# A change to a kernel

A Trainium2 kernel in Tile. Each change is traced through the code before it is run; then its result is given, and at the end why.

## The inputs

From the reference program:

~~~python
D_MODEL = 1024
BATCH = 1
SEQ = 1024
DEPTH = 2
PLE_DIM = 256
N_EVEN = (DEPTH + 1) // 2
N_ODD = DEPTH // 2
S5_WIDTH = D_MODEL // 2
S5_GROUP = 16
S5_GROUPS = S5_WIDTH // S5_GROUP
S5_STATE = 64
SB_HEAD_DIM = 64
SB_HEADS = (D_MODEL // 2) // SB_HEAD_DIM
SB_WIDTH = SB_HEADS * SB_HEAD_DIM
MIX_WIDTH = S5_WIDTH + SB_WIDTH
IN_WIDTH = S5_WIDTH + 3 * SB_WIDTH
Q_BLOCK = 128
POOL_WINDOWS = (2, 4, 8, 16)
POOL_GROUP = D_MODEL // len(POOL_WINDOWS)
D_FF = 4 * D_MODEL
EPS = 1e-6
DT_MIN = 1e-3
DT_MAX = 1e-1
kernel_name = "hybrid_s5_stickbreak_pool_trunk"
_first_inputs = setup_inputs
_narrow_inputs = setup_inputs
~~~

The reference program's inputs, by name, type and shape:

~~~text
x: float32 [1, 1024, 1024]
p: float32 [2, 1, 1024, 256]
ln_mix_even: float32 [1, 1024]
w_in_even: float32 [1, 1024, 2048]
s5_lambda_re: float32 [1, 32, 64]
s5_lambda_im: float32 [1, 32, 64]
s5_log_dt: float32 [1, 32]
s5_b_re: float32 [1, 32, 64, 16]
s5_b_im: float32 [1, 32, 64, 16]
s5_c_re: float32 [1, 32, 16, 64]
s5_c_im: float32 [1, 32, 16, 64]
s5_d: float32 [1, 512]
s5_w_glu: float32 [1, 512, 512]
sb_q_gain: float32 [1, 64]
sb_k_gain: float32 [1, 64]
w_out_even: float32 [1, 1024, 1024]
ln_mix_odd: float32 [1, 1024]
pool_w: float32 [1, 4, 256, 256]
pool_scale: float32 [1, 1024]
ln_mlp: float32 [2, 1024]
w_mlp_up: float32 [2, 1024, 4096]
w_mlp_down: float32 [2, 4096, 1024]
ln_ple: float32 [2, 1024]
w_ple_gate: float32 [2, 1024, 1024]
w_ple_up: float32 [2, 256, 1024]
~~~

## The kernel

This version passes the check below. Parts that the changes do not touch are left out, as marked.

~~~python
import itertools
import math
from contextlib import ExitStack
import numpy as np
import concourse.bass as bass
import concourse.tile as tile
from concourse import mybir
from concourse.masks import make_identity
F32 = mybir.dt.float32
F32R = mybir.dt.float32r
BF16 = mybir.dt.bfloat16
I32 = mybir.dt.int32
AF = mybir.ActivationFunctionType
ALU = mybir.AluOpType
PSUM = bass.MemoryType.PSUM
P = 128
SEQ = 1024
HT = 512
EPS = 1e-6
LN2_HI = 0.693359375
LN2_LO = -2.12194440e-4
PIO2_1 = 1.5703125
PIO2_2 = 4.837512969970703125e-4
PIO2_3 = 7.549789948768648e-8
MAGIC = 12582912.0
NEG = -1.0e30
CST, CST_N = {}, 0
# ... lines 28 to 30 left out
GAIN_N = 62
G_EVEN, G_ODD, G_POOL, G_MLP, G_PLE = 0, 8, 16, (24, 32), (40, 48)
class Kern:
    def __init__(self, ctx, tc, A):
        self.tc, self.nc, self.A = tc, tc.nc, A
        self.sb = ctx.enter_context(tc.tile_pool(name="sb", bufs=1))
        self.hi = ctx.enter_context(tc.tile_pool(name="hi", bufs=1))
        self.ps = ctx.enter_context(tc.tile_pool(name="ps", bufs=1, space=PSUM))
        self.bufs = dict(t2=3, acc=2, u=26, at=8, wq=4, r0=1, r1=1, wr=2, wh=8, mm=2, z=2, b=2, av=1, st=1)
        self.n = 0
    def t(self, shape, tag, dt=F32, name=None, bufs=None):
        self.n += 1
        if bufs is None:
            bufs = self.bufs.get(tag, 1)
        pool = self.sb if tag in ("u", "at", "wh") else self.hi
        return pool.tile(shape, dt, tag=tag, name=f"{name or tag}_{self.n}", bufs=bufs)
    def u(self, shape, name, dt=F32):
        return self.t(shape, "u", dt, name)
    def a(self, shape, name, dt=F32):
        return self.t(shape, "at", dt, name)
    def p(self, shape, tag, dt=F32):
        self.n += 1
        return self.ps.tile(shape, dt, tag=tag, name=f"{tag}_{self.n}", bufs=self.bufs[tag])
    def const(self, shape, name, dt=F32):
        return self.hi.tile(shape, dt, tag="c_" + name, name=name, bufs=1)
    def consts(self):
        nc, A, v = self.nc, self.A, self.nc.vector
# ... lines 58 to 76 left out
    def s5_block(self):
        self.blk = [[self.t([P, 1024], "wh", name="s5blk"), 0] for _ in range(4)]
    def s5t(self, shape, dt=F32):
        n = int(np.prod(shape[1:]))
        b = next(b for b in self.blk if b[1] + n <= 1024)
        ap = b[0][0:shape[0], b[1]:b[1] + n]
        b[1] += n
        if dt != F32:
            ap = ap.bitcast(dt)
        if len(shape) > 2:
            names = "abcd"[:len(shape) - 1]
            ap = ap.rearrange(f"p ({' '.join(names)}) -> p {' '.join(names)}", **dict(zip(names, shape[1:])))
        return ap
    def s5_small(self, name):
        if name not in self.small:
            self.small[name] = self.s5t([P, 16])
        return self.small[name]
# ... lines 94 to 113 left out
        k, r, r2, ps, pc, m, m1 = (self.s5_small(f"sc{i}") for i in range(7))
# ... lines 115 to 145 left out
    def s5_params(self):
        nc, A = self.nc, self.A
# ... lines 148 to 166 left out
        S = self.s5_small
# ... lines 168 to 178 left out
        AR, AI = AR2[:, :, 0, :], AI2[:, :, 0, :]
# ... lines 180 to 276 left out
        for lo in (0, 4):
# ... lines 278 to 285 left out
    def s5_pass(self, gt):
# ... lines 287 to 289 left out
        Y = self.Y[gt]
# ... lines 291 to 318 left out
        M = self.a([P, 8, P], "M")
# ... lines 320 to 325 left out
        VT = self.t([P, 8, P], "wq", name="VT")
# ... lines 327 to 341 left out
        U = self.a([P, 8, P], "U")
        for hb in range(2):
            pt = self.p([P, 4, P], "z")
            for i in range(4):
                nc.tensor.transpose(pt[:, i], uT[:, 4 * hb + i].rearrange("p r h -> p (r h)"), self.ident)
            nc.scalar.copy(out=U[:, 4 * hb:4 * hb + 4], in_=pt)
        yield
        co, si = tab[:, 0], tab[:, 1]
        V = []
        for ri in range(2):
            pv = self.p([P, 4, P], "z")
            for gl in range(8):
                m, g2 = gl // 2, gl % 2
                nc.tensor.matmul(pv[64 * g2:64 * g2 + 64, m], VT[:, 2 * m + ri, 64 * g2:64 * g2 + 64], U[:, gl],
                                 start=True, stop=True)
            V.append(pv)
        yield
        tt = lambda e, o, a, b, op: e.tensor_tensor(out=o, in0=a, in1=b, op=op)
        W, S = (self.t([P, 2, 4, P], "wq", name=nm) for nm in "WS")
        for ri in range(2):
# ... lines 362 to 365 left out
            for m in range(4):
                v.tensor_tensor_scan(out=S[:, ri, m], data0=self.mag8[:, 4 * gt + m:4 * gt + m + 1].to_broadcast([P, P]),
                                     data1=a[:, m], initial=0.0, op0=ALU.mult, op1=ALU.add)
            yield
        X = self.a([P, 2, 4, P], "X")
# ... lines 371 to 379 left out
        py = [self.p([P, 4, P], "z") for _ in range(2)]
# ... lines 381 to 390 left out
            nc.scalar.copy(out=yT[:, :, g2::2, :].rearrange("p t g h -> p g t h"),
                           in_=py[g2].rearrange("p g (t h) -> p g t h", h=16))
        yield
        for hb in range(2):
            pt = self.p([P, 4, P], "z")
            for i in range(4):
                nc.tensor.transpose(pt[:, i], yT[:, 4 * hb + i].rearrange("p g h -> p (g h)"), self.ident)
            self.last_y = nc.scalar.copy(out=Y[:, 4 * hb:4 * hb + 4, :], in_=pt)
        yield
    def split(self, src, hi, lo, hi_eng="a", lo_eng="v"):
        nc = self.nc
        if hi_eng == "a":
            nc.scalar.copy(out=hi, in_=src)
        else:
            nc.vector.tensor_copy(out=hi, in_=src)
        e = nc.vector if lo_eng == "v" else nc.gpsimd
        e.tensor_tensor(out=lo, in0=src, in1=hi.bitcast(F32), op=ALU.subtract)
    def act(self, K, name, tag="u"):
        out = []
        for k in range(0, K, 2):
            tg = tag if isinstance(tag, str) else tag[k // 2]
            hi, lo = (self.t([P, 2, HT], tg, F32R, name + e) for e in "hl")
            out += [(hi[:, i, :], lo[:, i, :]) for i in range(2)]
        return out
    def wload(self, src, K, tags=("wr", "wh"), hi_eng="a"):
        raw = self.t([P, 1024], tags[0], name="wr")
        hi, lo = (self.t([P, 1024], tags[1], F32R, name="w") for _ in range(2))
        self.nc.sync.dma_start(out=raw, in_=src)
        self.split(raw, hi, lo, hi_eng)
        return tuple(t.rearrange("p (k n) -> p k n", k=K) for t in (hi, lo))
    def gemm(self, ps, w, m, x, first=True, last=True, turn=0, going=False):
        K = len(x)
        cs = slice(m * P, (m + 1) * P)
        for n in range(K):
            k = (n + turn) % K
            (wh, wl), (xh, xl) = (w[0][:, k, cs], w[1][:, k, cs]), x[k]
            for i, (a, b) in enumerate(((wh, xh), (wl, xh), (wh, xl))):
                self.nc.tensor.matmul(ps, a, b, start=(first and n == 0 and i == 0),
                                      stop=(last and n == K - 1 and i == 2), skip_group_check=going)
    def gemm_wide(self, ps, w, x):
        for k in range(8):
            xh, xl = x[k]
            for i in range(3):
                for p, (wh, wl) in zip(ps, w):
                    a, b = ((wh, xh), (wl, xh), (wh, xl))[i]
                    self.nc.tensor.matmul(p, a[:, k], b, start=(k == 0 and i == 0), stop=(k == 7 and i == 2))
    def norm_add(self, hf, x, add_eng):
        nc = self.nc
        if self.acc[hf] is None:
            self.acc[hf] = self.t([P, HT], "acc")
            nc.scalar.activation(out=self.acc[hf], in_=x, func=AF.Square)
        else:
            sq = self.t([P, HT], "t2", name="sq")
            nc.scalar.activation(out=sq, in_=x, func=AF.Square)
            e = nc.vector if add_eng == "v" else nc.gpsimd
            e.tensor_tensor(out=self.acc[hf], in0=self.acc[hf], in1=sq, op=ALU.add)
    def rsqrt(self, ps, n, out):
        nc, v = self.nc, self.nc.vector
        a = self.t([P, HT], "t2", name="ra")
        nc.scalar.activation(out=a, in_=ps, func=AF.Ln, bias=self.eps, scale=1.0 / n)
        nc.scalar.activation(out=out, in_=a, func=AF.Exp, scale=-0.5)
        nc.scalar.activation(out=a, in_=out, func=AF.Square)
        v.scalar_tensor_tensor(out=a, in0=ps, scalar=n * EPS, in1=a, op0=ALU.add, op1=ALU.mult)
        v.tensor_scalar(out=a, in0=a, scalar1=-0.5 / n, scalar2=1.5, op0=ALU.mult, op1=ALU.add)
        v.tensor_tensor(out=out, in0=out, in1=a, op=ALU.mult)
    def norm_end(self, hf):
        ps = self.p([P, HT], "st")
        self.nc.tensor.matmul(ps, self.ones, self.acc[hf], start=True, stop=True)
        self.r[hf] = self.t([P, HT], f"r{hf}")
        self.rsqrt(ps, 1024.0, self.r[hf])
    def order(self, ins, after):
        if after is not None:
            self.tc.add_manual_dep(ins.ins, after.ins.name, mybir.DependencyInfo(
                mybir.DependencyClass.NoSync, mybir.DependencyReason.DATA), reason="order")
    def gained(self, x, gcol, hi, lo):
        g = self.gain[:, gcol:gcol + 1]
        self.nc.scalar.activation(out=hi, in_=x, func=AF.Copy, scale=g)
        self.nc.vector.scalar_tensor_tensor(out=lo, in0=x, scalar=g, in1=hi.bitcast(F32), op0=ALU.mult, op1=ALU.subtract)
    def plain(self, hf, k, x, out):
        if self.open[hf] % 8 == 0:
            self.acc[hf] = None
        self.open[hf] += 1
        g = self.gain[:, G_PLE[1] + k:G_PLE[1] + k + 1]
        self.nc.scalar.activation(out=out, in_=x, func=AF.Copy, scale=g)
        self.norm_add(hf, x, "v")
    def final(self, hf, k, x, gcol, add_eng="v", tag="u"):
        if self.open[hf] % 8 == 0:
            self.acc[hf], self.xg[hf] = None, self.act(8, "xg", tag)
        self.open[hf] += 1
        self.gained(x, gcol + k, *self.xg[hf][k])
        self.norm_add(hf, x, add_eng)
    def load_x(self, hf, after=None):
        x = []
        for k in range(0, 8, 2):
            t = self.u([P, 2, HT], "x")
            self.order(self.nc.sync.dma_start(out=t, in_=self.A["x"][hf][:, k:k + 2, :]), after)
            x += [t[:, 0, :], t[:, 1, :]]
        return x
    def proj_u(self):
        nc = self.nc
        self.gain = self.const([P, GAIN_N], "gain")
        nc.sync.dma_start(out=self.gain[:, 0:60], in_=self.A["gain"])
        x = [[self.u([P, 2, HT], "x") for _ in range(4)] for hf in range(2)]
        load = lambda hf, k: nc.sync.dma_start(out=x[hf][k], in_=self.A["x"][hf][:, 2 * k:2 * k + 2, :])
        w = [[self.t([P, 1024], tag, dt) for tag, dt in (("wr", F32), ("at", F32R), ("at", F32R))] for _ in range(2)]
        def wpart(i, b):
            raw, hi, lo = (t[:, b * HT:(b + 1) * HT] for t in w[i])
            nc.sync.dma_start(out=raw, in_=self.A["w_in"][i][:, b * HT:(b + 1) * HT])
            self.split(raw, hi, lo)
        for k in range(4):
            if k == 0:
# ... lines 502 to 506 left out
                continue
            load(0, k)
            for i in range(2):
                self.final(0, 2 * k + i, x[0][k][:, i, :], G_EVEN, "g")
        w = [tuple(t.rearrange("p (k n) -> p k n", k=8) for t in hl[1:]) for hl in w]
        for j in (2, 3):
            w.append(self.wload(self.A["w_in"][j], 8, ("wr", ("at", "wq")[j - 2])))
        self.consts()
        for k in range(4):
            load(1, k)
        ps = [self.p([P, HT], tag) for tag in "zzbb"]
        self.gemm_wide(ps[0:2], w[0:2], self.xg[0])
        self.norm_end(0)
        self.gemm_wide(ps[2:4], w[2:4], self.xg[0])
        for k in range(8):
            self.final(1, k, x[1][k // 2][:, k % 2, :], G_EVEN, "v")
        for j in range(4):
            self.put_u(0, j, ps[j])
        for j in range(4):
            ps = self.p([P, HT], "mm")
            self.gemm(ps, w[j], 0, self.xg[1])
            if j == 0:
                self.norm_end(1)
            self.put_u(1, j, ps)
            yield
    def proj(self, hf, m0, put, ws):
        for j in range(4):
            ps = self.p([P, HT], "mm")
            self.gemm(ps, next(ws), 0, self.xg[hf])
            put(hf, j, ps)
            yield
    def ahead(self, n, loads):
        ready = [load() for load in loads[:n]]
        for i in range(len(loads)):
            yield ready.pop(0)
            if i + n < len(loads):
                ready.append(loads[i + n]())
    def put_u(self, hf, j, ps):
        sp = lambda x: x.rearrange("p (c t) -> p c t", t=8)
        self.nc.vector.tensor_tensor(out=self.Y[j][:, :, 64 * hf:64 * hf + 64].rearrange("p t c -> p c t"),
                                     in0=sp(ps), in1=sp(self.r[hf]), op=ALU.mult)
    def qk_dst(self, which, hf, j):
        return (self.k if which else self.q)[hf][j // 2][:, j % 2, :]
    def put_qk(self, which, hf, j, ps):
        nc, v = self.nc, self.nc.vector
        if j == 0:
            self.sqs = []
# ... lines 554 to 556 left out
        nc.scalar.activation(out=sq, in_=d, func=AF.Square)
        self.sqs.append(sq)
        if j == 3:
            self.st = self.p([P, HT], "st")
            for i, sq in enumerate(self.sqs):
                nc.tensor.matmul(self.st[32 * i:32 * i + 32], self.sel, sq, start=True, stop=True)
        if j == 3:
# ... lines 564 to 566 left out
            nc.scalar.copy(out=hi, in_=r)
            v.scalar_tensor_tensor(out=r4, in0=hi.bitcast(F32), scalar=self.gain[:, 59:60], in1=r, op0=ALU.mult, op1=ALU.subtract)
            for i in range(4):
                pb = self.p([P, HT], "b")
# ... lines 571 to 573 left out
    def put_v(self, hf, j, ps):
        nc = self.nc
        t = self.t([P, HT], "t2", name="vT")
        nc.vector.tensor_tensor(out=t, in0=ps, in1=self.r[hf], op=ALU.mult)
        pt = self.p([P, 4, P], "b")
        for i in range(4):
            nc.tensor.transpose(pt[:, i], t[:, i * P:(i + 1) * P], self.ident)
        nc.scalar.copy(out=self.v[2 * hf + j // 2][:, :, j % 2 * P:j % 2 * P + P], in_=pt)
    def attention(self):
        nc, v = self.nc, self.nc.vector
        self.av = [[], []]
        units = [(hf, pair, i, hs) for hf in range(2) for pair in range(4) for i in range(4)
                 for hs in (((0, 1),), ((0,), (1,)))[hf]]
        state = {}
        banks = itertools.cycle("z"), itertools.cycle(("z", "z", "st"))
        def scores(new):
            hf, pair, i, _ = new[0]
            N = (4 * hf + i + 1) * P
            heads = []
            for unit in new:
                W = len(unit[3]) * N
# ... lines 595 to 613 left out
        def softplus(unit):
            zs, na, rz, N = state[unit]
            nc.scalar.activation(out=na, in_=na, func=AF.Exp)
            nc.scalar.activation(out=na, in_=na, func=AF.Ln, bias=1.0)
            for n in range(len(unit[3])):
                rev = slice((n + 1) * N - 1, n * N - 1 if n else None, -1)
                v.tensor_tensor_scan(out=rz[:, rev], data0=na[:, rev], data1=rz[:, rev], initial=0.0, op0=ALU.add, op1=ALU.add)
        def weights(unit):
            zs, na, rz, N = state[unit]
            v.tensor_tensor(out=zs, in0=zs, in1=rz, op=ALU.subtract)
            nc.scalar.activation(out=zs, in_=zs, func=AF.Exp)
        def turned(unit):
            zs, wT, _, N = state[unit]
            n_all = len(unit[3]) * N // P
            for k0 in range(0, n_all, 4):
                k1 = min(n_all, k0 + 4)
                pt = self.p([P, HT], "b")
                for kb in range(k0, k1):
                    nc.tensor.transpose(pt[:, (kb - k0) * P:(kb - k0 + 1) * P], zs[:, kb * P:(kb + 1) * P], self.ident)
                nc.scalar.copy(out=wT[:, k0 * P:k1 * P], in_=pt[:, 0:(k1 - k0) * P])
        def values(done):
            hf, pair, i, _ = done[0]
            nk = 4 * hf + i + 1
# ... lines 637 to 641 left out
            for kb in range(nk):
                for o in range(2):
                    cs = slice(pair % 2 * P + o * 64, pair % 2 * P + o * 64 + 64)
                    w, at = (wT[0], o * nk + kb) if len(wT) == 1 else (wT[o], kb)
                    nc.tensor.matmul(self.avp[64 * o:64 * o + 64, i * P:(i + 1) * P], self.v[kb // 4 * 2 + pair // 2][:, kb % 4, cs],
                                     w[:, at * P:(at + 1) * P], start=(kb == 0), stop=(kb == nk - 1))
            if i == 3:
                self.split(self.avp, *self.av[hf][pair])
        for n in range(len(units) + 4):
            back = lambda lag: units[n - lag] if 0 <= n - lag < len(units) else (None, None, None, None)
            if back(4)[0] == 0:
                values([back(4)])
# ... lines 654 to 668 left out
    def glu(self):
# ... lines 670 to 675 left out
        yield
        w = [self.wload(self.A["w_glu"][i], 4) for i in range(2)]
        sp = lambda x: x.rearrange("p (t c) -> p t c", t=8)
        e = [self.u([P, 8, P], "e") for _ in range(4)]
        for hf in range(2):
# ... lines 681 to 684 left out
            for m in range(4):
                ps = self.p([P, HT], "mm")
                self.gemm(ps, w[m // 2], m % 2, Yp)
                nc.scalar.activation(out=e[m][:, :, cs], in_=sp(ps), func=AF.Exp, scale=-1.0)
                if hf == 1:
                    nc.scalar.activation(out=e[m], in_=e[m], func=AF.Ln, bias=1.0)
                    nc.scalar.activation(out=e[m], in_=e[m], func=AF.Exp, scale=-1.0)
                    nc.vector.tensor_tensor(out=self.Y[m], in0=self.Y[m], in1=e[m], op=ALU.mult)
                yield
    def out_s5(self, hf, h, last=False):
        mix = self.act(4, "mix")
        for m in range(4):
            nat = lambda x: x.rearrange("p (c t) -> p t c", t=8)
            self.split(self.Y[m][:, :, 64 * hf:64 * hf + 64], *(nat(x) for x in mix[m]))
        yield from self.w_out(0, hf, mix, h, last)
    def w_out(self, part, hf, mix, h, last=False, tag="wh"):
        for n in range(8):
            if n % 2 == 0:
                w = self.wload(self.A["w_out"][4 * part + n // 2], 4, ("wr", tag))
            ps = self.p([P, HT], "mm")
            self.gemm(ps, w, n % 2, mix)
            self.nc.vector.tensor_tensor(out=h[n], in0=h[n], in1=ps, op=ALU.add)
            if last:
                self.final(hf, n, h[n], G_MLP[0], "v")
            yield
    def mlp(self, i, f, halves, h, tag="at"):
        nc, v = self.nc, self.nc.vector
        load = lambda m: self.wload(self.A["w_up"][i, 4 * f + m], 8)
        n_up = 2 if tag == "wh" else 4
        up = [load(m) for m in range(n_up)]
        hid = {}
        for hf in halves:
            x = self.xg[hf]
            hid[hf] = self.act(4, "hid", tag)
            for m in range(4):
                ps = self.p([P, HT], "mm")
                self.gemm(ps, up[m], 0, x)
                if self.r[hf] is None:
                    self.norm_end(hf)
                hi, lo = hid[hf][m]
                t = self.t([P, HT], "t2", name="relu")
                v.scalar_tensor_tensor(out=t, in0=ps, scalar=0.0, in1=self.r[hf], op0=ALU.max, op1=ALU.mult)
                nc.scalar.activation(out=hi, in_=t, func=AF.Square)
                nc.scalar.activation(out=t, in_=t, func=AF.Square)
                v.tensor_tensor(out=lo, in0=t, in1=hi.bitcast(F32), op=ALU.subtract)
                if m + n_up < 4:
                    up.append(load(m + n_up))
                yield
        dn = None
        for hf in halves:
            for m in range(8):
                ps = self.p([P, HT], "mm")
                if m % 2 == 0:
                    dn = self.wload(self.A["w_down"][i, 4 * f + m // 2], 4)
                self.gemm(ps, dn, m % 2, hid[hf])
                v.tensor_tensor(out=h[hf][m], in0=h[hf][m], in1=ps, op=ALU.add)
                yield
    def order7(self, i, f, nm, h, xq):
        A, H = self.A, {}
        up, down = {}, {}
        for a in range(2):
            for b in range(2):
                if nm == 2:
                    up[a, b] = [A["w_up"][i, 4 * f + 2 * a + b]]
                    down[a, b] = [A["w_down"][i, 4 * f + 2 * b + a]]
                else:
                    up[a, b] = [A["w_up"][i, 4 * f + 4 * a + 2 * b + j] for j in range(2)]
                    down[a, b] = [A["w_down"][i, 4 * f + 4 * b + 2 * j + a] for j in range(2)]
        H = {}
        U = dict(order=(1, 2, 5, 6, 7, 3, 4), src=up, K=4, T=nm, prep=self.prep_x, X=xq, put=self.put_up, H=H, nm=nm)
        D = dict(order=(1, 5, 6, 7, 3, 4, 2), src=down, K=nm, T=4, prep=self.prep_h, H=H, put=self.put_down, h=h, nm=nm)
        return [U, D]
    TAGS7 = {(0, 0): "wq", (0, 1): "u", (1, 0): "wq", (1, 1): "wr"}
    def load7(self, ph, *quads):
        q = ph.setdefault("q", {})
        for ab in quads:
            q[ab] = []
            for src in ph["src"][ab]:
                t = self.t([P, 1024], self.TAGS7[ab], name="q7")
                self.nc.sync.dma_start(out=t, in_=src)
                q[ab].append(t)
    def wsplit7(self, raws):
        out = []
        for x in raws:
            hi, lo = (self.t([P, 1024], "wh", F32R, name="w") for _ in range(2))
            self.split(x, hi, lo)
            out.append((hi, lo))
        return out
    def comb(self, o, a, b, op, eng="v"):
        (self.nc.vector if eng == "v" else self.nc.gpsimd).tensor_tensor(out=o, in0=a, in1=b, op=op)
    def prep_w(self, ph, n):
        q = ph["q"]
        q11, q12, q21, q22 = q[0, 0], q[0, 1], q[1, 0], q[1, 1]
        to, a, b, op = {5: (q21, q21, q22, ALU.add), 6: (q11, q21, q11, ALU.add), 7: (q21, q11, q22, ALU.subtract),
                        3: (q11, q11, q12, ALU.add)}.get(n, ((), (), (), None))
        for z in zip(to, a, b):
            self.comb(*z, op)
        return self.wsplit7({1: q11, 2: q12, 5: q21, 6: q11, 7: q21, 3: q11, 4: q22}[n])
# ... lines 783 to 795 left out
    def pair7(self, nm):
        return tuple(self.t([P, 2, HT], "at", F32R, nm + e) for e in "hl")
    def less(self, o, a, b):
        self.nc.vector.scalar_tensor_tensor(out=o, in0=a, scalar=-1.0, in1=b, op0=ALU.mult, op1=ALU.subtract)
    def prep_x(self, ph, n):
        x11, x21, x22, t2 = ph["X"]
# ... lines 802 to 814 left out
    def prep_x_gate(self, ph, n):
        x11, x21, x22, t2 = ph["X"]
        out = []
        for j in range(2):
            hi, lo = self.pair7("xs")
            if n in (1, 6, 2, 3):
                self.split({1: x11, 6: t2, 2: x21, 3: x22}[n][j], hi, lo)
            else:
                a, b = {5: (x22, t2), 7: (t2, x11), 4: (t2, x21)}[n]
                for e in range(2):
                    t = self.t([P, HT], "t2", name="xt")
                    self.comb(t, a[j][:, e, :], b[j][:, e, :], ALU.subtract)
                    self.split(t, hi[:, e, :], lo[:, e, :])
            out += [(hi[:, e, :], lo[:, e, :]) for e in range(2)]
        return out
    def prep_h(self, ph, n):
        H = ph["H"]
        h11, h12, h21, h22 = (H.get(ab) for ab in ((0, 0), (0, 1), (1, 0), (1, 1)))
        src = {1: h11, 5: h11, 6: h11, 2: h21, 7: h12, 3: h22, 4: h11}[n]
        out = []
        for j in range(ph["nm"] // 2):
            if n in (5, 7):
                a, b = {5: (h11, h12), 7: (h22, h12)}[n]
                self.comb(src[j], a[j], b[j], ALU.subtract)
            elif n in (6, 4):
                self.less(h11[j], h11[j], {6: h22, 4: h21}[n][j])
# ... lines 841 to 844 left out
    def put_up(self, ph, n, t, ps):
        nc, v = self.nc, self.nc.vector
        H = ph["H"]
        add = lambda x: v.tensor_tensor(out=x, in0=x, in1=ps, op=ALU.add)
        def tile(a, b):
            if t == 0 and (a, b) not in H:
                H[a, b] = [self.u([P, 2, HT], "H") for _ in range(ph["nm"] // 2)]
            return H[a, b][t // 2][:, t % 2, :]
        def end(x, src, sign):
            nc.scalar.activation(out=x, in_=src, func=AF.Relu, scale=sign)
            nc.scalar.activation(out=x, in_=x, func=AF.Square)
        if n == 1:
            nc.scalar.copy(out=tile(0, 0), in_=ps)
        elif n == 5:
            nc.scalar.copy(out=tile(1, 1), in_=ps)
        elif n == 6:
            nc.scalar.copy(out=tile(0, 1), in_=ps)
        elif n == 4:
            end(tile(1, 0), ps, -1.0)
        else:
            a, b, sign = {2: (0, 0, 1.0), 7: (1, 1, -1.0), 3: (0, 1, 1.0)}[n]
            x = tile(a, b)
            add(x)
            end(x, x, sign)
    def gate(self, ph, n, part, x, bank):
        nc, v = self.nc, self.nc.vector
        H = ph["H"]
        done = {6: (0, 1), 1: (0, 0), 7: (1, 1), 4: (1, 0)}.get(n)
        pu = {}
        def fetch():
            a, hf = done[0], 1 - done[1]
            for src, key, make in ((self.A["w_pu"][1, a], ("w", a), self.u), (self.A["p"][1, hf], ("p", hf), self.a)):
                if self.held.get(key[0], (None,))[0] != key:
                    raw = self.t([P, 1024], "wq", name="pl")
                    nc.sync.dma_start(out=raw, in_=src)
                    hi, lo = (make([P, 1024], "pl", F32R) for _ in range(2))
                    self.split(raw, hi, lo)
                    self.held[key[0]] = key, (hi, lo)
        def embed():
            w, e = (tuple(y.rearrange("p (k n) -> p k n", k=2) for y in self.held[key][1]) for key in "wp")
            for t in range(4):
                pu[t] = bank()
                self.gemm(pu[t], w, t, [tuple(y[:, k, :] for y in e) for k in range(2)])
        def tile(a, b, t):
            if (a, b) not in H:
                H[a, b] = [self.u([P, 2, HT], "H") for _ in range(2)]
            return H[a, b][t // 2][:, t % 2, :]
        def put(t, ps):
# ... lines 893 to 900 left out
            elif n == 6:
                to((1, 1), (1, 1))
                self.comb(tile(0, 1, t), tile(0, 1, t), tile(1, 1, t), ALU.add)
                to((1, 0), (1, 0))
            elif n == 7:
                to((1, 0), (1, 0))
                to((1, 1), (1, 1))
            if done:
                m, hf = 4 * done[0] + t, 1 - done[1]
                y, hk = tile(*done, t), ph["h"][hf][m]
                for cs in (slice(0, HT),) if (n, t) != (4, 3) else (slice(0, 256), slice(256, HT)):
                    tt = lambda o, a, b, op: v.tensor_tensor(out=o[:, cs], in0=a[:, cs], in1=b[:, cs], op=op)
                    if n == 4:
                        tt(y, y, ps, ALU.subtract)
                    tt(y, y, self.r[hf], ALU.mult)
                    nc.scalar.activation(out=y[:, cs], in_=y[:, cs], func=AF.Sigmoid)
                    tt(y, y, pu[t], ALU.mult)
                    if n == 4 and t < 3:
                        self.comb(hk, hk, y, ALU.add)
                    else:
                        tt(hk, hk, y, ALU.add)
                    nc.sync.dma_start(out=self.A["out"][m, :, hf * HT + cs.start:hf * HT + cs.stop], in_=hk[:, cs])
        if done:
            fetch()
        if n == 4:
            embed()
            for t in range(4):
                ps = bank()
                for k in range(4):
                    self.gemm(ps, part(k), t, [x[k]], k == 0, k == 3)
                put(t, ps)
            return
        ps = [bank() for _ in range(4)]
        for k in range(4):
            for t in range(4):
                self.gemm(ps[t], part(k), t, [x[k]], k == 0, k == 3)
        if n == 1:
            self.preload()
            for hf in (0, 1):
                self.norm_end(hf)
        if done:
            embed()
        for t in range(4):
            put(t, ps[t])
    def put_down(self, ph, n, t, ps):
        hA, hB = ph["h"]
        x, op = {1: (hB[t], ALU.add), 2: (hB[t], ALU.add), 5: (hA[4 + t], ALU.subtract), 6: (hA[t], ALU.add),
                 7: (hA[4 + t], ALU.subtract), 3: (hA[t], ALU.add), 4: (hB[4 + t], ALU.subtract)}[n]
        self.nc.vector.tensor_tensor(out=x, in0=x, in1=ps, op=op)
    BANKS7 = ("z", "z", "b", "b"), ("mm", "mm", "av", "st")
    FREE7 = {"up": {7: ((0, 0),), 3: ((1, 0), (0, 1)), 4: ((1, 1),)}, "down": {7: ((0, 0),), 3: ((1, 0),), 4: ((1, 1),), 2: ((0, 1),)}}
    def seven(self, phases, after=lambda ph, n: None):
        jobs = [(p, n) for p in range(len(phases)) for n in phases[p]["order"]]
        turn = itertools.count()
        chain = {}
        def prep(p, n):
            ph = phases[p]
            x = ph["prep"](ph, n)
            w = ph.get("prep_w", self.prep_w)(ph, n)
            if "gate" not in ph and p + 1 < len(phases):
                self.load7(phases[p + 1], *self.FREE7["up" if ph["order"][1] == 2 else "down"].get(n, ()))
            return w, x
        def banks(p, n, T):
            which = {1: 0, 6: 0, 7: 0, 4: 0, 5: 1, 3: 1, 2: 2}[n]
            if n in (1, 5, 2):
                tags = self.BANKS7[(p + min(which, 1)) % 2]
                chain[which] = [self.p([P, HT], tag) for tag in (tags[2:] if T == 2 and n == 2 else tags[:T])]
            return chain[which]
        ready = prep(*jobs[0])
        for at, (p, n) in enumerate(jobs):
            (w, x), ph = ready, phases[p]
            if at + 1 < len(jobs):
                ready = prep(*jobs[at + 1])
            kk = ph["K"] // len(w)
            views = [tuple(y.rearrange("p (k n) -> p k n", k=kk) for y in hl) for hl in w]
            part = lambda k: tuple(y[:, k % kk:k % kk + 1, :] for y in views[k // kk])
            if "gate" in ph:
                tags = sum(self.BANKS7, ())
                ph["gate"](ph, n, part, x, lambda: self.p([P, HT], tags[next(turn) % 8]))
            else:
                for t, ps in enumerate(banks(p, n, ph["T"])):
                    for k in range(ph["K"]):
                        self.gemm(ps, part(k), t, [x[k]], k == 0 and n in (1, 5, 2), k == ph["K"] - 1, going=True)
                    ph["put"](ph, n, t, ps)
            after(p, n)
            yield
    def mlp_rest(self, i, h, xq):
        hA, hB = h
        phases = self.phases
        for f, nm in ((1, 2), (4, 4), (6, 4)):
            phases += self.order7(i, f, nm, h, xq)
        def after(p, n):
            if p != mark:
# ... lines 994 to 1006 left out
        def last(n):
            if n not in (7, 3, 4, 2):
                return
            hf, k0, which = {7: (0, 4, 2), 3: (0, 0, 3), 4: (1, 4, 1), 2: (1, 0, 0)}[n]
            gx[which] = [self.u([P, 2, HT], "X") for _ in range(2)]
            for t in range(4):
                self.plain(hf, k0 + t, h[hf][k0 + t], gx[which][t // 2][:, t % 2, :])
            if n == 2:
                for a, b, c in zip(gx[3], gx[2], gx[0]):
                    self.comb(a, b, a, ALU.subtract)
                    self.comb(a, a, c, ALU.add)
        gx = [None] * 4
        mark = len(phases) - 1
        if i == 1:
            phases.append(dict(src={(a, b): [self.A["w_gate"][1, 4 * a + 2 * b + j] for j in range(2)]
                                    for a in range(2) for b in range(2)},
                               order=(3, 2, 1, 5, 6, 7, 4), K=4, T=4, prep=self.prep_x_gate, prep_w=self.prep_w_gate, X=gx, gate=self.gate, H={},
                               nm=4, h=h))
        yield from self.seven(phases, after)
    def raws(self, hf):
        x = []
        for k in range(0, 8, 2):
            t = self.u([P, 2, HT], "X")
            for e in range(2):
                hi, lo = self.xg[hf][k + e]
                self.comb(t[:, e, :], hi.bitcast(F32), lo.bitcast(F32), ALU.add)
            self.comb(t, t, self.r[hf].unsqueeze(1).to_broadcast([P, 2, HT]), ALU.mult)
            x.append(t)
        return x[:2], x[2:]
    def mlp_all(self, i, h):
        solo = self.mlp(i, 0, (1,), h)
        xq = []
        self.phases = self.order7(i, 2, 4, h, xq)
        self.load7(self.phases[0], (0, 0), (1, 0))
        x12, x22 = self.raws(0)
        self.load7(self.phases[0], (0, 1))
        run(steps(solo, 4))
        x11, x21 = self.raws(1)
        for a, b, c in zip(x12, x22, x11):
            self.comb(a, a, b, ALU.subtract)
            self.comb(a, a, c, ALU.subtract)
        xq += [x11, x21, x22, x12]
        run(steps(solo, 4))
        run(solo)
        self.load7(self.phases[0], (1, 1))
        run(self.mlp_rest(i, h, xq))
    def ple_load(self, i):
        load = lambda tag, src: (self.t([P, 1024], tag, name="pl"), src)
        self.early = [load("wq", self.A["p"][i, 0]), load("wq", self.A["w_pu"][i, 0]), load("wq", self.A["w_gate"][i, 0]),
                      load("wq", self.A["p"][i, 1])]
        for t, src in self.early:
            self.nc.sync.dma_start(out=t, in_=src)
    def ple_split(self):
        out = []
        for (raw, _), tag in zip(self.early, ("at", "wh", "wh", "at")):
            hi, lo = (self.t([P, 1024], tag, F32R, name="pl") for _ in range(2))
            self.split(raw, hi, lo)
            out.append((hi, lo))
        for hf in range(2):
            self.pt[hf] = [tuple(x[:, k * HT:(k + 1) * HT] for x in out[3 * hf]) for k in range(2)]
        v = lambda hl, K: tuple(t.rearrange("p (k n) -> p k n", k=K) for t in hl)
        self.early = v(out[1], 2), v(out[2], 8)
    def ple(self, i, halves, h):
        nc, v = self.nc, self.nc.vector
        A = self.A
        jobs = [(m, hf) for m in range(8) for hf in halves]
        early, self.early = self.early or (None, None), None
        wu = {0: early[0] or self.wload(A["w_pu"][i, 0], 2)}
        w = {0: early[1] or self.wload(A["w_gate"][i, 0], 8)}
        ups, depth, x = [], 4, list(self.xg)
        def up(at):
            if at < len(jobs):
                m, hf = jobs[at]
                if m // 4 not in wu:
                    wu[1] = self.wload(A["w_pu"][i, 1], 2)
                ups.append(self.p([P, HT], "zb"[at // 2 % 2]))
                self.gemm(ups[at], wu[m // 4], m % 4, self.pt[hf])
        for at in range(depth):
            up(at)
        for at, (m, hf) in enumerate(jobs):
            if m + 1 not in w and m < 7:
                w[m + 1] = self.wload(A["w_gate"][i, m + 1], 8)
            hk = h[hf][m]
            ps = self.p([P, HT], "mm")
            self.gemm(ps, w[m], 0, x[hf], turn=4)
            if self.r[hf] is None:
                self.preload()
                self.norm_end(hf)
            sg = self.t([P, HT], "t2", name="sg")
            v.tensor_tensor(out=sg, in0=ps, in1=self.r[hf], op=ALU.mult)
            self.last_act = nc.scalar.activation(out=sg, in_=sg, func=AF.Sigmoid)
            v.tensor_tensor(out=sg, in0=sg, in1=ups[at], op=ALU.mult)
            v.tensor_tensor(out=hk, in0=hk, in1=sg, op=ALU.add)
            up(at + depth)
            if i == 1:
                nc.sync.dma_start(out=A["out"][m, :, hf * HT:(hf + 1) * HT], in_=hk)
            else:
                self.final(hf, m, hk, G_ODD, "v", ("at", "at", "u", "u"))
            yield
        for hf in halves:
            self.r[hf] = None
    def pool(self, hf, h):
        nc, v, g = self.nc, self.nc.vector, self.nc.gpsimd
        xg = self.xg[hf]
        self.preload()
        add = lambda e, o, a, b: e.tensor_tensor(out=o, in0=a, in1=b, op=ALU.add)
        win = {}
        def start(m):
            gi = m // 2
            ps = self.p([P, HT], "av")
            if m % 4 == 0:
                self.pw = self.wload(self.A["pool_w"][m // 4], 4)
            wt = [t[:, 2 * (gi % 2):2 * (gi % 2) + 2] for t in self.pw]
            self.gemm(ps, wt, m % 2, xg[2 * gi:2 * gi + 2])
            if m == 0:
                self.norm_end(hf)
            z, nx = (self.t([P, 16 + HT], "wq", name=nm) for nm in ("pz", "win"))
            if hf == 0:
                g.memset(z[:, 0:16], 0.0)
            else:
                nc.scalar.copy(out=z[:, 0:16], in_=self.halo[:, m, :])
            v.scalar_tensor_tensor(out=z[:, 16:], in0=ps, scalar=self.gain[:, G_POOL + m:G_POOL + m + 1], in1=self.r[hf],
                                   op0=ALU.mult, op1=ALU.mult)
            if gi == 0:
                add(v, nx[:, 16:], z[:, 16:], z[:, 15:15 + HT])
            else:
                w = 2 << gi
                first = 0.0
                if hf == 1:
                    first = self.tail[:, m:m + 1]
                v.tensor_tensor_scan(out=nx[:, 16:], data0=z[:, 16:], data1=z[:, 16 - w:16 + HT - w], initial=first,
                                     op0=ALU.add, op1=ALU.subtract)
            if hf == 0:
                nc.scalar.copy(out=self.halo[:, m, :], in_=z[:, HT:])
                if gi:
                    nc.scalar.copy(out=self.tail[:, m:m + 1], in_=nx[:, 15 + HT:])
            v.tensor_tensor(out=h[m], in0=h[m], in1=z[:, 16:], op=ALU.subtract)
            win[m] = nx, z
        def finish(m):
            gi = m // 2
            cur, _ = win.pop(m)
            if hf == 0:
                v.tensor_tensor(out=cur[:, 16:32], in0=cur[:, 16:32], in1=self.corr[:, gi, :], op=ALU.mult)
            v.scalar_tensor_tensor(out=h[m], in0=cur[:, 16:], scalar=0.5 / (1 << gi), in1=h[m], op0=ALU.mult, op1=ALU.add)
            self.final(hf, m, h[m], G_MLP[1])
        start(0)
        for m in range(8):
            if m < 7:
                start(m + 1)
            finish(m)
            yield
        self.r[hf] = None
    def preload(self):
        load = lambda: self.nc.scalar.preload_act_table_set("natural_log_exp_and_others")
        if self.last_act is None:
            return load()
        with self.tc.issue_after(self.last_act.ins):
            load()
    def build(self):
        nc, v = self.nc, self.nc.vector
        self.acc, self.av, self.pair_end, self.last_act = {}, {}, {}, None
        self.open, self.held = [0, 0], {}
        self.xg, self.r, self.pt = [None, None], [None, None], [None, None]
        self.preload()
        self.Y = [self.u([P, 8, P], "Y") for _ in range(4)]
        s5 = chain(self.s5_params(), *(self.s5_pass(gt) for gt in range(4)))
        self.k, self.q, self.v = [[], []], [[], []], []
        ws = self.ahead(2, [lambda c=c: self.wload(self.A["w_in"][c], 8) for _ in range(2)
                            for c in (8, 9, 10, 11, 12, 13, 14, 15, 4, 5, 6, 7)])
        def kvq(hf):
            self.k[hf] = [self.u([P, 2, HT], "k") for _ in range(2)]
            yield from self.proj(hf, 8, lambda *a: self.put_qk(1, *a), ws)
            self.v += [self.u([P, 4, 2 * P], "v") for _ in range(2)]
            yield from self.proj(hf, 12, self.put_v, ws)
            self.q[hf] = [self.u([P, 2, HT], "q") for _ in range(2)]
            yield from self.proj(hf, 4, lambda *a: self.put_qk(0, *a), ws)
        att = self.attention()
        h = [None, None]
        kv = chain(self.proj_u(), kvq(0), kvq(1))
        weave(steps(kv, 20), s5, 2.6)
        run(s5)
        weave(kv, att, 4.05)
        self.r = [None, None]
        weave(self.glu(), att, 3.08)
        h[0] = self.load_x(0)
        run(steps(att, 3))
        weave(self.w_out(1, 0, self.av[0], h[0]), att, 2.6)
        h[1] = self.load_x(1)
        weave(self.out_s5(1, h[1]), att, 2.6)
        weave(self.out_s5(0, h[0], True), att, 2.6)
        solo = self.mlp(0, 0, (0,), h, "wh")
        weave(steps(solo, 4), att, 5.1)
        weave(steps(solo, 5), att, 2.6)
        run(att)
        run(self.w_out(1, 1, self.av[1], h[1], True, "wq"))
        run(solo)
        self.mlp_all(0, h)
        self.halo = self.ident.rearrange("p (m t) -> p m t", t=16)
        self.tail = self.identb.bitcast(F32)[:, 0:8]
        self.corr = self.maskb.bitcast(F32).rearrange("p (g t) -> p g t", t=16)
        nc.sync.dma_start(out=self.maskb.bitcast(F32), in_=self.A["corr"])
        run(self.ple(0, (0,), h))
        ple_b = self.ple(0, (1,), h)
        run(steps(ple_b, 1))
        pool = self.pool(0, h[0])
        weave(ple_b, pool, 1.5)
        run(pool)
        solo = self.mlp(1, 0, (0,), h, "at")
        run(steps(solo, 1))
        pool = self.pool(1, h[1])
        weave(solo, pool, 0.71)
        run(pool)
        self.mlp_all(1, h)
def chain(*gens):
    for gen in gens:
        yield from gen
def steps(gen, n):
    for _ in range(n):
        yield next(gen)
def run(gen):
    for _ in gen:
        pass
def weaving(main, bg, rate):
    due = 0.0
    for at in main:
        due += rate
        while due >= 1.0:
            next(bg, None)
            due -= 1.0
        yield at
def weave(main, bg, rate):
    run(weaving(main, bg, rate))
def _layout(inp):
    f = {k: np.asarray(a) for k, a in inp.items()}
    c = np.ascontiguousarray
    col = lambda a: a.reshape(-1, P).T
    A = {}
    def cols(w, n):
        k = w.shape[0] // P
        return c(w.reshape(k, P, -1, n).transpose(2, 1, 0, 3).reshape(-1, P, k * n))
# ... lines 1247 to 1251 left out
    blocks = lambda w, k, n: w.reshape(-1, k, P, w.shape[1] // n, n).transpose(3, 0, 2, 1, 4).reshape(-1, P, k * n)
    A["w_up"] = np.stack([np.concatenate([blocks(w[:, :512], 8, 128), blocks(w[:, 512:1024], 4, 256), blocks(w[:, 1024:], 2, 512)])
                          for w in f["w_mlp_up"]])
    A["w_down"] = np.stack([np.concatenate([cols(w[:512], 256)] + [cols(b, 512) for b in w[512:].reshape(14, 256, 1024)])
# ... lines 1256 to 1266 left out
    two = lambda a: np.concatenate([a, a])[:, None]
    A["gain"] = c(np.concatenate(
        [col(f["ln_mix_even"][0]), col(f["ln_mix_odd"][0]), col(f["pool_scale"][0]), col(f["ln_mlp"][0]), col(f["ln_mlp"][1]),
         col(f["ln_ple"][0]), col(f["ln_ple"][1]), two(f["sb_q_gain"][0]), two(f["sb_k_gain"][0]), np.full((P, 1), EPS, np.float32),
# ... lines 1271 to 1290 left out
def kernel(**inputs):
# ... lines 1292 to 1294 left out
    arrays, A = {}, {}
    for name, a in _layout(inputs).items():
        arrays["in_" + name] = a
        A[name] = nc.dram_tensor("in_" + name, a.shape, mybir.dt.from_np(a.dtype), kind="ExternalInput").ap()
    A["out"] = nc.dram_tensor("out_h", (8, P, SEQ), F32, kind="ExternalOutput").ap()
# ... lines 1300 to 1306 left out
~~~

## The check

Each version is built for the chip and then run in the instruction-level simulator with its race detector on. The run must end, and the outputs must be finite and agree with the reference within bounds. A version can fail by a data race, a semaphore race, a deadlock, NaN or inf, wrong values, a read of memory that it has not written, or a refusal by the build. The simulator fills memory that was never written with NaN and refuses most reads of bytes that still belong to an earlier tile. Tile gives a tile its slot at its first write; tiles of one tag take their slots in the order in which the code first writes them, while other ready work may be reordered; a deadlock over slots is found when the kernel is built.

## Change 1, to the kernel above

~~~diff
--- before.py
+++ after.py
@@ -406,10 +406,11 @@
         e = nc.vector if lo_eng == "v" else nc.gpsimd
         e.tensor_tensor(out=lo, in0=src, in1=hi.bitcast(F32), op=ALU.subtract)
     def act(self, K, name, tag="u"):
-        out = []
+        out, self.whole = [], []
         for k in range(0, K, 2):
             tg = tag if isinstance(tag, str) else tag[k // 2]
             hi, lo = (self.t([P, 2, HT], tg, F32R, name + e) for e in "hl")
+            self.whole.append((hi.bitcast(F32), lo.bitcast(F32)))
             out += [(hi[:, i, :], lo[:, i, :]) for i in range(2)]
         return out
     def wload(self, src, K, tags=("wr", "wh"), hi_eng="a"):
@@ -476,6 +477,7 @@
     def final(self, hf, k, x, gcol, add_eng="v", tag="u"):
         if self.open[hf] % 8 == 0:
             self.acc[hf], self.xg[hf] = None, self.act(8, "xg", tag)
+            self.xw[hf] = self.whole
         self.open[hf] += 1
         self.gained(x, gcol + k, *self.xg[hf][k])
         self.norm_add(hf, x, add_eng)
@@ -523,7 +525,7 @@
         for j in range(4):
             self.put_u(0, j, ps[j])
         for j in range(4):
-            ps = self.p([P, HT], "mm")
+            ps = self.p([P, HT], ("mm", "mm", "av", "z")[j])
             self.gemm(ps, w[j], 0, self.xg[1])
             if j == 0:
                 self.norm_end(1)
@@ -707,11 +709,11 @@
             if last:
                 self.final(hf, n, h[n], G_MLP[0], "v")
             yield
-    def mlp(self, i, f, halves, h, tag="at"):
+    def mlp(self, i, f, halves, h, tag="at", up=()):
         nc, v = self.nc, self.nc.vector
         load = lambda m: self.wload(self.A["w_up"][i, 4 * f + m], 8)
         n_up = 2 if tag == "wh" else 4
-        up = [load(m) for m in range(n_up)]
+        up = list(up) + [load(m) for m in range(len(up), n_up)]
         hid = {}
         for hf in halves:
             x = self.xg[hf]
@@ -869,9 +871,10 @@
     def gate(self, ph, n, part, x, bank):
         nc, v = self.nc, self.nc.vector
         H = ph["H"]
-        done = {6: (0, 1), 1: (0, 0), 7: (1, 1), 4: (1, 0)}.get(n)
+        quarters = {6: (0, 1), 1: (0, 0), 7: (1, 1), 4: (1, 0)}
+        done = quarters.get(n)
         pu = {}
-        def fetch():
+        def fetch(done):
             a, hf = done[0], 1 - done[1]
             for src, key, make in ((self.A["w_pu"][1, a], ("w", a), self.u), (self.A["p"][1, hf], ("p", hf), self.a)):
                 if self.held.get(key[0], (None,))[0] != key:
@@ -920,8 +923,8 @@
                     else:
                         tt(hk, hk, y, ALU.add)
                     nc.sync.dma_start(out=self.A["out"][m, :, hf * HT + cs.start:hf * HT + cs.stop], in_=hk[:, cs])
-        if done:
-            fetch()
+        if done or n == 2:
+            fetch(done or quarters[1])
         if n == 4:
             embed()
             for t in range(4):
@@ -1023,25 +1026,36 @@
                                order=(3, 2, 1, 5, 6, 7, 4), K=4, T=4, prep=self.prep_x_gate, prep_w=self.prep_w_gate, X=gx, gate=self.gate, H={},
                                nm=4, h=h))
         yield from self.seven(phases, after)
-    def raws(self, hf):
+    def joined(self, hf):
         x = []
-        for k in range(0, 8, 2):
-            t = self.u([P, 2, HT], "X")
-            for e in range(2):
-                hi, lo = self.xg[hf][k + e]
-                self.comb(t[:, e, :], hi.bitcast(F32), lo.bitcast(F32), ALU.add)
-            self.comb(t, t, self.r[hf].unsqueeze(1).to_broadcast([P, 2, HT]), ALU.mult)
-            x.append(t)
+        for hi, lo in self.xw[hf]:
+            self.comb(lo, hi, lo, ALU.add)
+            self.comb(lo, lo, self.r[hf].unsqueeze(1).to_broadcast([P, 2, HT]), ALU.mult)
+            x.append(lo)
         return x[:2], x[2:]
-    def mlp_all(self, i, h):
-        solo = self.mlp(i, 0, (1,), h)
-        xq = []
-        self.phases = self.order7(i, 2, 4, h, xq)
+    def normed(self, hf, h, gcol):
+        x = [self.u([P, 2, HT], "X") for _ in range(4)]
+        for k in range(8):
+            self.nc.vector.scalar_tensor_tensor(out=x[k // 2][:, k % 2, :], in0=h[k], scalar=self.gain[:, gcol + k:gcol + k + 1],
+                                                in1=self.r[hf], op0=ALU.mult, op1=ALU.mult)
+        return x[:2], x[2:]
+    def first_up(self, i):
+        return [self.wload(self.A["w_up"][i, m], 8) for m in range(2)]
+    def between(self, i, solo):
+        run(steps(solo, 1))
+        self.norm_end(1)
+        up = self.first_up(i)
+        run(solo)
+        return up
+    def mlp_all(self, i, h, up):
+        solo = self.mlp(i, 0, (1,), h, up=up)
+        self.phases = self.order7(i, 2, 4, h, xq := [])
         self.load7(self.phases[0], (0, 0), (1, 0))
-        x12, x22 = self.raws(0)
+        run(steps(solo, 2))
+        x12, x22 = self.joined(0)
         self.load7(self.phases[0], (0, 1))
-        run(steps(solo, 4))
-        x11, x21 = self.raws(1)
+        run(steps(solo, 2))
+        x11, x21 = self.normed(1, h[1], G_MLP[i])
         for a, b, c in zip(x12, x22, x11):
             self.comb(a, a, b, ALU.subtract)
             self.comb(a, a, c, ALU.subtract)
@@ -1166,7 +1180,7 @@
         nc, v = self.nc, self.nc.vector
         self.acc, self.av, self.pair_end, self.last_act = {}, {}, {}, None
         self.open, self.held = [0, 0], {}
-        self.xg, self.r, self.pt = [None, None], [None, None], [None, None]
+        self.xg, self.xw, self.r, self.pt = ([None, None] for _ in range(4))
         self.preload()
         self.Y = [self.u([P, 8, P], "Y") for _ in range(4)]
         s5 = chain(self.s5_params(), *(self.s5_pass(gt) for gt in range(4)))
@@ -1199,8 +1213,7 @@
         weave(steps(solo, 5), att, 2.6)
         run(att)
         run(self.w_out(1, 1, self.av[1], h[1], True, "wq"))
-        run(solo)
-        self.mlp_all(0, h)
+        self.mlp_all(0, h, self.between(0, solo))
         self.halo = self.ident.rearrange("p (m t) -> p m t", t=16)
         self.tail = self.identb.bitcast(F32)[:, 0:8]
         self.corr = self.maskb.bitcast(F32).rearrange("p (g t) -> p g t", t=16)
@@ -1214,9 +1227,9 @@
         solo = self.mlp(1, 0, (0,), h, "at")
         run(steps(solo, 1))
         pool = self.pool(1, h[1])
-        weave(solo, pool, 0.71)
+        weave(steps(solo, 7), pool, 1.2)
         run(pool)
-        self.mlp_all(1, h)
+        self.mlp_all(1, h, self.between(1, solo))
 def chain(*gens):
     for gen in gens:
         yield from gen
~~~

### Trace

1. The diff in order.
   - `act` records `self.whole`, the F32 views of each hi/lo pair. No new tile.
   - `final` stores that list in `self.xw[hf]`.
   - `proj_u`: the four second-half products take PSUM tags mm, mm, av, z instead of four mm.
   - `mlp` accepts preloaded `up` and loads only the rest (tags wr and wh).
   - `gate`: `fetch` takes the quarter as an argument and also runs at n == 2 (tags wq, u, at).
   - `raws` is replaced by `joined` (writes in place into the lo tiles) and `normed` (four new u tiles from h, gain and r).
   - `first_up` and `between` are new: one step of the old solo, `norm_end(1)`, two `w_up` loads (four wh tiles), then the rest of the old solo.
   - `mlp_all` takes `up` and interleaves 2 + 2 steps.
   - `build`: `xw` is added, both `mlp_all` calls go through `between`, and the pool weave covers seven solo steps at rate 1.2.

2. `act`/`final`. `hi.bitcast(F32)` is a view of a [P, 2, HT] tile of 4-byte elements. Is `self.whole` overwritten before it is kept? `self.xg[hf] = ..., self.act(8, ...)` is followed at once by `self.xw[hf] = self.whole`. Each hf keeps its own list of four pairs.

3. `proj_u` tags. At j = 2 the tag is av (one slot) and at j = 3 it is z (two slots). The earlier z tiles are ps[0] and ps[1], read by `put_u(0, j, ps[j])` for all j before this loop. Their last readers do not depend on j = 3, so the slot is freed. Each new product is read by `put_u(1, j, ps)`. The s5 generator also uses z, but these reads precede whatever follows in code order. Closed.

4. `joined`. `self.comb(lo, hi, lo, ALU.add)` is an elementwise in-place VectorE add of SBUF tiles, and the following multiply by r[0] is also in place. Who still reads xg[0]? For i = 0 the old solo's up products read it, and they are traced earlier, so Tile orders the write after them. r[0] was made by `norm_end(0)` in that solo. No unwritten bytes are read.

5. `normed`. It reads h[1], the gain columns `G_MLP[i]` and r[1]. Is h[1] still the MLP input? The solo for hf 1 is stepped 2 + 2 times first, covering only the four up products. Its down products, which add into h[1], come at later steps, so the values are the same as xg[1] times r[1]. `between` calls `norm_end(1)` after all eight `final` calls for hf 1, so acc[1] is complete. In the solo, `if self.r[hf] is None` is then false, which is right.

6. `between` for i = 0, counted by hand. The old solo is `self.mlp(0, 0, (0,), h, "wh")`. It yields 4 times for the ups and 8 times for the downs. `steps(solo, 4)` covers the ups; `steps(solo, 5)` covers down m = 0 to 4. In `between`, `run(steps(solo, 1))` covers m = 5. Remaining are m = 6 and m = 7, and m = 6 begins with `if m % 2 == 0: dn = self.wload(...)`.

7. The wh slots at that point; the pool has wh=8.
   - `hid[hf] = self.act(4, "hid", tag)` with tag "wh" makes 2 pairs, four wh tiles. Every down product reads all four through `self.gemm(ps, dn, m % 2, hid[hf])`, so they live until m = 7 ends.
   - dn for m = 4, 5: two tiles, released after the m = 5 product.
   - `first_up(0)` runs `wload` twice, with `tags[1]` = "wh": four tiles.
   - dn for m = 6, 7: two tiles, first written after the four of `first_up`.
   `w_out(1, 1, ..., "wq")` keeps its weights out of wh, so it changes nothing here.

8. Can they be placed? hid holds 4, dn(4) holds 2, the first up weight takes the last 2. The second up weight waits for dn(4), which m = 5 frees. Now hid 4 + up 4 = 8, and dn(6) needs two slots. Which of the eight could be freed?
   - hid needs the products m = 6 and m = 7, which read dn(6).
   - up[0] and up[1] are read by `self.gemm(ps, up[m], 0, x)` in the new solo inside `mlp_all`.

9. Might the new solo's up products run early, as other ready work, and free up[0]? Their result is `ps = self.p([P, HT], "mm")`. Tiles of one tag are first written in code order, and the mm tiles of m = 6 and m = 7 come earlier in the code. The m = 6 tile's first write is its product, which needs dn(6). So the up products cannot get an mm slot ahead of it. The cycle is: dn(6) waits for a wh slot, held by up[0]/up[1]/hid; those wait for products that come after m = 6; m = 6 waits for dn(6).

10. Did the old code avoid this? It ran `run(solo)` before `mlp_all`, so dn(6) was placed (hid 4 + dn(4) 2 + dn(6) 2 = 8) before any new up weight. The order reversed by `between` is what oversubscribes the tag.

11. `between` for i = 1, for comparison. That solo uses tag "at", so hid is not in wh. Steps done: 1 + 7 gives four ups and m = 0 to 3; `between` adds m = 4, with dn(4). Then dn(4) 2 + up 4 + dn(6) 2 = 8 wh tiles, which fits. The count that fits here is 4 short for i = 0, because hid lies in wh there; releasing dn(4) recovers only 2.

12. `mlp` with `up`: `load(m) for m in range(2, 4)` loads the remaining two for tag "at"; `up[m]` for m = 0 to 3 is complete, and `first_up` uses f = 0 indices as `4 * f + m` does. Closed.

13. `gate`. At n == 2 the fetch takes quarter (0, 0), key ("w", 0) and ("p", 1). The n == 1 fetch finds the same keys in `self.held` and skips. Its wq raw tiles come earlier than before; `prep_w_gate` and parts of `gate` are left out, so the slot order there is not settled. It lies after step 8 in any case.

14. Weighing. The numeric changes of steps 4 and 5 hold. The slot cycle of steps 7 to 9 depends only on printed counts and on the first-write order of wh and mm, so it is met on every schedule, when the kernel is built. The forecast is a deadlock over the wh slots in the first `between`.

Verdict before the run: it deadlocks (chance of passing: 4 in 100).

### Result

The version deadlocked.

~~~text
DeadlockException: Deadlock detected!
Tile w_918_5303 (needed by I-5306, InstTensorCopy from kernel.py::403) is waiting for a slot of tag 'wh' of pool 'sb' (bufs=8); all of that tag's slots are held by hidh_784_4553, hidh_786_4555, hidl_785_4554, hidl_787_4556, w_911_5290, w_912_5291, w_914_5296, w_915_5297.
Tile wr_928_5349 (needed by I-5352, InstDMACopy from kernel.py::419) is waiting for a slot of tag 'wr' of pool 'hi' (bufs=2); all of that tag's slots are held by wr_917_5302, wr_925_5343.
Tile q7_1035_5937 (needed by I-5938, InstDMACopy from kernel.py::766) is waiting for a slot of tag 'wq' of pool 'hi' (bufs=4); all of that tag's slots are held by q7_921_5335, q7_922_5337, q7_923_5339, q7_924_5341.
If the tiles on a line above must be live at the same time, raise bufs= for their tag or give some of them another tag.
  line 1313, in kernel: with tile.TileContext(nc) as tc:
~~~

## Trying a fix

Steps 7 to 9 found this fault. `w_918` is the m = 6 down weight's hi tile, made after `first_up`; the eight `wh` holders are four `hid` tiles and `w_911`, `w_912`, `w_914`, `w_915`. For i = 0 that down weight must precede `first_up`.

~~~diff
--- before.py
+++ after.py
@@ -1043,5 +1043,5 @@
         return [self.wload(self.A["w_up"][i, m], 8) for m in range(2)]
     def between(self, i, solo):
-        run(steps(solo, 1))
+        run(steps(solo, 2 - i))
         self.norm_end(1)
         up = self.first_up(i)
~~~

For i = 0 two steps cover m = 5 and 6, so the last down weight is placed first: hid 4 + dn 2 + up[0] 2 = 8. up[1] waits for dn, which m = 7 frees without any new `wh` tile. For i = 1 the order stays, at 2 + 4 + 2. The main risk is the earlier `gate` fetch: its `wq`, `u` and `at` slots depend on left-out weight preparation and were never exercised past this deadlock. Chance of passing: 77 in 100.

The patched version was refused by the build.

~~~text
DOES NOT COMPILE: [INTERNAL_ERROR] [NCC_INLA001] Unhandled exception with message: === BIR verification failed ===
Reason: Instruction output is consumed by FP32r matmult I-4560 but is not rounded to FP32r
Instruction: I-5419
Opcode: TensorTensor
Instruction Source: (TensorTensor: I-5419)Source Kernel "kernel:"File "kernel.py",line 776
Output index: 0
Argument AP:
Access Pattern: [[1024,128],[1,1024]]
Offset: 0
Memory Location: {xgl_690_4119}@SB<0,102528>(128x4096)#Internal DebugInfo: <xgl_690_4119||[128, 2, 512]>
[cut]
~~~

### A second try, on top of the first

The first fault is gone: the slots were all placed, and a refusal that the deadlock hid now shows. I-5419, the TensorTensor inside `comb` at line 776, writes a full [P, 2, HT] pair into `xgl_690_4119`, an `xg` lo tile made as F32R. FP32r matmult I-4560 reads that location, a product of `gemm` traced earlier. `joined` is the writer: `self.comb(lo, hi, lo, ALU.add)` and the multiply after it store through the F32 view kept in `self.whole`, so nothing rounds them. Step 4 judged only order and coverage, not dtype. The check goes by location, so later writing is no excuse. Storing through an F32R view would round the joined value and lose what the lo part carries. The sum needs an F32 tile of its own, as `raws` had. `normed` cannot serve half 0, since `h[0]` already holds down products.

~~~diff
--- before.py
+++ after.py
@@ -1030,7 +1030,8 @@
         x = []
         for hi, lo in self.xw[hf]:
-            self.comb(lo, hi, lo, ALU.add)
-            self.comb(lo, lo, self.r[hf].unsqueeze(1).to_broadcast([P, 2, HT]), ALU.mult)
-            x.append(lo)
+            t = self.u([P, 2, HT], "X")
+            self.comb(t, hi, lo, ALU.add)
+            self.comb(t, t, self.r[hf].unsqueeze(1).to_broadcast([P, 2, HT]), ALU.mult)
+            x.append(t)
         return x[:2], x[2:]
     def normed(self, hf, h, gcol):
~~~

Both F32 writes now land in F32 tiles, and the F32R pair is only read. In `u`, h 8 + xg 16 + two X = 26; each sum then frees a hi and a lo for the next X. Afterwards h 8 + xg[1] 8 + X 4 + q7 2 + the four of `normed` = 26, as many as in place. The printed code shows no other F32 write into an F32R tile; a further refusal behind the cut message, or a race, remains possible. Chance of passing: 88 in 100.

The patched version passed the check.

The run confirms both mends: no deadlock, no refusal, and outputs within bounds in the simulator, though not on a chip. The patch cures both faults and keeps the early loads. It gives up the in-place sums of `joined`, and for i = 0 it starts the loads one step later. "must precede `first_up`" is too strong: hid 4 + up[0] 2 + dn 2 = 8, so only up[1] has to follow. The first forecast's risk guessed at left-out lines.

## Why change 1 failed

The check states the rule of the deadlock: tiles of one tag are first written in code order, so a later tile cannot take a slot ahead of an earlier one. Before the change `run(solo)` stood ahead of `mlp_all`, so the old solo had placed its last down weight before any new up weight.

The second fault has a rule of its own, given by the build's refusal: the output of a TensorTensor such as I-5419, written to a location (here the tile `xgl_690`) that an FP32r matmul reads, has to be rounded to FP32r. `raws` kept it by writing its sums into new F32 tiles and only reading the hi and lo tiles.

On a chip. The build stops while the instructions are being ordered, so no program exists and nothing reaches a chip.

The trace in hindsight. Steps 7 to 9 decided the deadlock and hold: the holders printed are the ones they listed. No reordering freed an up weight. The message prints no "mm" line, so that link of step 9 is from the code.

Step 4 missed the second fault: it weighed readers and unwritten bytes, not the dtype of a write through an F32 view. So step 14's word that the numeric change of step 4 holds was too wide; the build refused it.

Step 11's count for i = 1 was left as it stood and was placed in the patched version, and so was the earlier fetch whose `wq` order step 13 left open. Step 3's s5 remark rests on left-out lines of `s5_params` and `s5_pass`, but its tags passed too.

To carry over. When weight loads are moved ahead of the tail of a suspended generator, count the shared tag's slots from that exact yield, once for each load of the tag that the tail has yet to make: that load, plus the moved loads, plus the tiles that the tail still reads at that point. Once the tail has no such load left, a moved load may wait for slots that the tail frees, as up[1] does in the patched version. When a tile is reused in place, check also the dtype that its other readers ask of every write.
